# A change to a kernel

A Trainium2 kernel in raw Bass. Each change is traced through the code before it is run; then its result is given, and at the end why.

## The inputs

From the reference program:

~~~python
D_MODEL = 1024
BATCH = 1
SEQ = 256
DEPTH = 2
CHUNK = 64
N_MIXERS = 2
N_A_LAYERS = (DEPTH + 1) // 2
N_B_LAYERS = DEPTH // 2
N_VRES = max(N_B_LAYERS - 1, 0)
PLE_DIM = 256
D_FF = 2816
RMS_EPS = 1e-6
GMLP_BLOCK = 128
GMLP_WIDTH = 2 * D_MODEL
GMLP_GROUPS = 8
GMLP_GROUP_DIM = GMLP_WIDTH // GMLP_GROUPS
LN_EPS = 1e-5
RWKV_HEAD_DIM = 64
RWKV_HEADS = D_MODEL // RWKV_HEAD_DIM
DECAY_LORA = 64
AAA_LORA = 64
MV_LORA = 32
GATE_LORA = 160
GN_EPS = 64e-5
N_MIXERS_2 = 3
D_HEAD = 64
ROT_DIM = D_HEAD // 4
ROPE_THETA = 500000.0
NEG_INF = -1e30
N_NORMS = 8
A_PAIRS = ((128, 1), (512, 4), (2048, 16))
A_HEADS = 8
A_BLOCK = 64
B_HEADS = 16
B_KV_HEADS = 4
B_RADIUS = 128
B_BLOCK = 128
C_HEADS = 16
GRID_W = 64
NA_ROWS = 8
NA_COLS = 16
NA_QC = 16
NA_KC = 2 * NA_QC
_drawn_inputs = setup_inputs
def setup_inputs(seed=0):
    out = dict(first_inputs(seed))
    for name, value in second_inputs(seed + 1).items():
        if name != "x":
            out[name + "_2"] = value
    return out
def setup_inputs(seed=0):
    import zlib
    import numpy as np
    out = dict(_drawn_inputs(seed))
    spreads = {}
    factors = {'b_a0': 2.72, 'b_k_k': 8.0, 'b_sink_2': 8.0}
    for name, (base, spread) in spreads.items():
        noise = np.random.default_rng([zlib.crc32(name.encode()), seed]).standard_normal(out[name].shape)
        drawn = base * np.exp(spread * noise) if base else spread * noise
        out[name] = __import__('jax').numpy.asarray(drawn.astype(out[name].dtype))
    for name, factor in factors.items():
        out[name] = (out[name] * factor).astype(out[name].dtype)
    return out
~~~

## The kernel

This version passes the check below. Parts that the changes do not touch are left out, as marked.

~~~python
from contextlib import ExitStack
import numpy as np
import concourse.bass as bass
from concourse import mybir
F32 = mybir.dt.float32
F32R = mybir.dt.float32r
BF16 = mybir.dt.bfloat16
ALU = mybir.AluOpType
ACT = mybir.ActivationFunctionType
AX = mybir.AxisListType.X
P = 128
T = 2
S = T * P
# ... lines 14 to 28 left out
N_RAW = 3
N_W = 7
STAGES = (("ffn", 0, 0, 0), ("gmlp", 0, 0, 0), ("ffn", 0, 0, 1), ("ple", 0, 0, 0),
# ... lines 32 to 80 left out
    def up(self, *key, by=1):
        assert key not in self.now, (self.name, key)
        self.value += by
        self.now[key] = self.value
        return self.sem, by
    def restart(self):
        self.said, self.now, self.value = self.now, {}, 0
class On:
    def __init__(self, e, final):
        self.e, self.final, self.passed = e, final, {}
    def wait_ge(self, count, *key):
        if self.final:
            value = count.said[key]
            if self.passed.get(count.name, 0) < value:
                self.passed[count.name] = value
                self.e.wait_ge(count.sem, value)
    def wait_all(self, these):
        for count, *key in these:
            self.wait_ge(count, *key)
class Nothing:
    def then_inc(self, *a):
        return self
# ... lines 103 to 106 left out
    def activation(self, *a, **k):
        return self
    def tensor_tensor(self, *a, **k):
        return self
    def tensor_scalar(self, *a, **k):
        return self
    def scalar_tensor_tensor(self, *a, **k):
        return self
# ... lines 115 to 131 left out
        self.at, self.size, self.last = at, (k1 - k0) * n, last
class Layer:
    def __init__(self, nk, blocks, chunks, first, kc=4, pc=2, head=1, tail=1):
# ... lines 135 to 147 left out
        self.first = first
# ... lines 149 to 155 left out
def layers_of(A):
    layers, chunks = {}, []
    def add(n, name, nk, blocks, **k):
        first = sum(len(l.parts) for l in layers.values())
# ... lines 160 to 164 left out
    for n, (kind, block, layer, i) in enumerate(STAGES):
        if kind == "ffn":
            w13, w2 = (("ffn_w13", "ffn_w2"), ("ffn_wi_2", "ffn_wo_2"))[block]
# ... lines 168 to 181 left out
        elif kind == "dilated":
# ... lines 183 to 190 left out
        else:
            wg, wp = (("ple_w_gate", "ple_w_proj"), ("ple_gate_2", "ple_proj_2"))[block]
# ... lines 193 to 195 left out
class Net:
    def __init__(self, nc, A, out, ctx, stages):
# ... lines 198 to 200 left out
        self.last_part = sum(len(l.parts) for (n, _), l in self.layers.items() if n < stages)
        self.all_chunks = sum(1 for c in self.chunks if c[3] < self.last_part)
        def at(name, offset, shape, dt):
            return nc.alloc_sbuf_tensor_at(name, shape, dt, offset=BASE + offset)
# ... lines 205 to 210 left out
        self.GT = at("GT", o, [P, 2, P], F32)
# ... lines 212 to 222 left out
        self.XH = at("XH", o, [P, DK, S], F32R)
        self.XL = at("XL", o + 8192, [P, DK, S], F32R)
# ... lines 225 to 233 left out
        EO = o
# ... lines 235 to 241 left out
        PO = o
        self.PT = at("PT", o, [P, T, PD], F32)
        self.PH = at("PH", o + 2048, [P, PD // P, S], F32R)
        self.PL = at("PL", o + 4096, [P, PD // P, S], F32R)
        o += 6144
# ... lines 247 to 253 stand in the diff
        self.gYL = at("gYL", EO + 16384, [P, 16, S], F32R)
        self.gWR = [self.gW, at("gWR", EO + 28672, [P, 8, P], F32)]
        wide = [P, T, D]
        self.R = at("rR", EO, wide, F32)
        self.K = at("rK", EO + 8192, wide, F32)
# ... lines 259 to 281 left out
        first, second = (RO + ((c0 + i) % N_RAW) * 8192 for i in (1, 2))
# ... lines 283 to 318 left out
        def count(name):
            self.counts.append(Count(ctx.enter_context(nc.semaphore(name)), name))
            return self.counts[-1]
        self.d_raw = [count(f"d_raw{i}") for i in range(N_RAW)]
        self.d_first = count("d_first")
        self.d_bc = [count(f"d_bc{i}") for i in range(3)]
        self.d_h = [count(f"d_h{t}") for t in range(T)]
        self.d_g, self.d_ident, self.d_late, self.d_p = (count(f"d_{x}") for x in ("g", "ident", "late", "p"))
        self.d_out = count("d_out")
        self.d_one = {}
        for x in ("ws", "masks", "cum", "g1", "a1", "w1", "g2", "g2b0", "g2b1", "a2", "w2", "lnx0", "lnx1", "rk0", "rk1",
                  "dil", "dilrope", "gqa", "gqarope", "sink"):
# ... lines 331 to 338 stand in the diff
        self.sc, self.tanh, self.gate, self.gated = (count(x) for x in ("sc", "tanh", "gate", "gated"))
        self.hid_hi, self.hid_lo = count("hid_hi"), count("hid_lo")
        self.weighed, self.msum, self.rstd, self.resid = (count(x) for x in ("weighed", "msum", "rstd", "resid"))
        self.p_hi, self.p_lo, self.embedded, self.gated_e = (count(x) for x in ("p_hi", "p_lo", "embedded", "gated_e"))
        self.product = count("product")
        self.moved = count("moved")
        self.made = count("made")
        self.figured = count("figured")
        self.columns, self.used_columns, self.place = {}, 0, {}
        self.restart()
    def restart(self):
# ... lines 350 to 352 left out
        self.bank_busy = [[] for _ in range(8)]
        self.bc_busy = [[] for _ in range(3)]
        self.last_square = None
    def bank(self, i):
        return self.banks[i // 2][:, (i % 2) * 512:(i % 2) * 512 + 512]
# ... lines 358 to 364 left out
    def gains(self, n):
        kind, block, layer, i = STAGES[n]
        return block, (layer * 8 + NORM_IN[kind][i]) * DK
    def gain_out(self, n):
        kind, block, layer, i = STAGES[n]
        return self.A[("norm_g", "norm_g_2")[block]][layer, NORM_OUT[kind][i]]
    def follows(self, n):
        return n + 1 < len(STAGES) and STAGES[n + 1][0] != "rwkv"
    def pe_keep(self, pe, bank, count):
        for i in range(count):
# ... lines 375 to 382 left out
    def turn_bank(self, pe, key, *until):
        i = 6 + self.n_turns % 2
        self.n_turns += 1
        self.place["turn", key] = i
        return self.take_bank(pe, i, *until)
    def linear(self, pe, n, name, xh, xl, ready, until, during):
        layer = self.layers[n, name]
        step, pairs = 0, {}
        for t, p in layer.order:
# ... lines 392 to 397 left out
            hi = self.wh[p.j % N_W][:, 0:p.size].rearrange("p (k n) -> p k n", n=p.n)
            lo = self.wl[p.j % N_W][:, 0:p.size].rearrange("p (k n) -> p k n", n=p.n)
            pe.wait_ge(self.rounded, p.j)
            pe.wait_ge(self.left, p.j)
            for k in range(p.k0, p.k1):
                step += 1
                during(step)
                pe.wait_all(ready(k, t))
                a, b = xh[:, k, t * P:(t + 1) * P], xl[:, k, t * P:(t + 1) * P]
                h, l = hi[:, k - p.k0, :], lo[:, k - p.k0, :]
                pe.e.matmul(o, a, h, start=(k == 0), stop=False)
                pe.e.matmul(o, a, l, start=False, stop=False)
# ... lines 410 to 416 stand in the diff
            pe.wait_ge(self.resid, n - 1, t, b)
        for i in range(4):
            k = 4 * b + i
# ... lines 420 to 426 stand in the diff
        for i in range(2):
            for t in range(T):
                pe.wait_ge(self.gated, n, b, t)
                m = pe.e.transpose(bank[:, i * S + t * P:i * S + (t + 1) * P],
                                   hid[:, t * FB + i * P:t * FB + (i + 1) * P], self.ident[:, :])
        m.then_inc(*self.turned.up("hid", n, b))
    def pe_turn_next(self, pe, n, name, step):
        layer = self.layers[n, name]
        if self.follows(n) and n + 1 < self.n_stages and layer.tail == 4:
            if step == layer.steps - 2:
                self.pe_turn_x(pe, n + 1, 0, 0)
# ... lines 438 to 444 stand in the diff
            self.pe_turn_x(pe, n, 1, 1)
    def pe_start(self, pe):
        bank = self.turn_bank(pe, "gains", (self.consts, "gains"))
        pe.wait_ge(self.d_ident)
        pe.wait_ge(self.d_g)
        pe.e.transpose(bank[:, 0:P], self.TMP[:, 0, 0, 0:P], self.ident[:, :]).then_inc(*self.turned.up("gains"))
        for b in range(2):
            self.pe_turn_x(pe, 0, 0, b)
    def pe_late(self, pe):
        gs = self.TMP[:, 0, 0, :]
        bank = self.turn_bank(pe, "late", (self.consts, "late"))
# ... lines 456 to 459 left out
    def pe_turn_p(self, pe, n):
        bank = self.turn_bank(pe, ("p", n + 1), (self.p_hi, n + 1), (self.p_lo, n + 1))
# ... lines 462 to 467 left out
    def pe_ffn(self, pe, n):
        second = STAGES[n][3] == 1
        def up(step):
            if n == 0 and step == 4:
                pe.wait_all(self.bank_busy[1])
                self.pe_keep(pe, self.bank(1), 6)
            self.pe_turn_own(pe, n, step)
            if n == 0 and step == 30:
                self.pe_late(pe)
            if second and step == 40:
                self.pe_turn_p(pe, n)
            if step == 32:
                self.pe_turn_hidden(pe, n, 0)
            elif step >= 44 and (step - 44) % 16 == 0:
                self.pe_turn_hidden(pe, n, (step - 44) // 16 + 1)
# ... lines 483 to 486 left out
        self.linear(pe, n, "up", self.XH, self.XL, self.x_ready(n), lambda b, t: [(self.gated, n, b, t)], up)
        self.linear(pe, n, "out", self.AH, self.AL, lambda k, t: [(self.hid_hi, n, k // 2), (self.hid_lo, n, k // 2)],
                    lambda b, t: [(self.weighed, n, 1, t)], down)
    def pe_ple(self, pe, n):
        self.linear(pe, n, "embed", self.PH, self.PL, lambda k, t: [(self.p_hi, n), (self.p_lo, n)],
                    lambda b, t: [(self.embedded, n, b, t)], lambda step: self.pe_turn_own(pe, n, step))
        self.linear(pe, n, "out", self.XH, self.XL, self.x_ready(n), lambda b, t: [(self.tanh, n, b, t)],
# ... lines 494 to 499 left out
    def round(self, act, j):
# ... lines 501 to 505 left out
            act.wait_ge(self.used[1], j - N_W)
        act.e.activation(self.wh[j % N_W][:, 0:p.size], self.raw[p.chunk % N_RAW][:, p.at:p.at + p.size],
                         ACT.Copy).then_inc(*self.rounded.up(j))
    def square(self, act, x, total, *key):
        if self.last_square is not None:
# ... lines 511 to 520 stand in the diff
            if n == 0:
                act.wait_ge(self.d_h[t])
            else:
                act.wait_ge(self.resid, n - 1, t, b)
            self.square(act, self.H[:, t, b * 512:(b + 1) * 512], ss[:, b:b + 1], "x", n, t, b)
    def act_own(self, act, n, i):
# ... lines 527 to 531 left out
        own = STAGES[n][0] == "dilated"
# ... lines 533 to 540 left out
    def act_out(self, act, n):
# ... lines 542 to 544 left out
        for i, p in enumerate(layer.parts):
            tail = i - (len(layer.parts) - layer.tail)
            if STAGES[n][0] == "ffn" and i == 2:
# ... lines 548 to 568 left out
    def before_rwkv(self, n):
        return n + 1 < self.n_stages and STAGES[n + 1][0] == "rwkv"
    def goes_on(self, n):
        return self.follows(n) and n + 1 < self.n_stages
    def act_start(self, act):
        act.e.dma_start(self.ident[:, :], self.A["c_ident"]).then_inc(*self.d_ident.up(by=16))
        act.wait_ge(self.turned, "gains")
        act.e.activation(self.GT[:, 0, :], self.bank(self.place["turn", "gains"])[:, 0:P], ACT.Copy).then_inc(
            *self.consts.up("gains"))
# ... lines 578 to 584 left out
    def act_late(self, act):
        bank = self.bank(self.place["turn", "late"])
        act.wait_ge(self.turned, "late")
        act.e.activation(self.GT[:, 1, :], bank[:, 0:P], ACT.Copy).then_inc(*self.consts.up("gains2"))
        act.e.activation(self.MT[:, 0:56], bank[:, P:P + 56], ACT.Copy).then_inc(*self.consts.up("late"))
    def act_hidden(self, act, n, b):
        bank = self.bank(self.place["turn", ("hid", n, b)])
        act.wait_ge(self.turned, "hid", n, b)
        act.e.activation(self.AH[:, 2 * b:2 * b + 2, :], bank.rearrange("p (k s) -> p k s", k=2), ACT.Copy).then_inc(
            *self.hid_hi.up(n, b))
    def act_p(self, act, n):
        bank = self.bank(self.place["turn", ("p", n + 1)])
        act.wait_ge(self.turned, "p", n + 1)
        act.e.activation(self.PH[:, :, :], bank.rearrange("p (k s) -> p k s", k=2), ACT.Copy).then_inc(
            *self.p_hi.up(n + 1))
    def act_ffn(self, act, n):
        layer = self.layers[n, "up"]
        sc = self.cols(2 * T, "sc", n)
        for i, p in enumerate(layer.parts):
# ... lines 604 to 606 left out
            if STAGES[n][3] == 1 and i == 9:
# ... lines 608 to 613 left out
            if i % 4 == 3:
                b = i // 4
                for t in range(T):
# ... lines 617 to 620 left out
                    act.e.activation(self.att[b % 3][:, t * FB:(t + 1) * FB], self.pair((n, "up", b))[t][:, 0:FB],
                                     ACT.Tanh, scale=sc[:, t:t + 1]).then_inc(*self.tanh.up(n, b, t))
        self.act_out(act, n)
    def act_ple(self, act, n):
        layer = self.layers[n, "embed"]
        for i, p in enumerate(layer.parts):
# ... lines 627 to 630 left out
            for t in range(T):
                act.wait_ge(self.used[t], layer.end[i])
                act.wait_ge(self.resid, n - 1, t, 1)
                act.e.activation(self.TMP[:, t, i, 0:512], self.pair((n, "embed", i))[t], ACT.Copy).then_inc(
# ... lines 635 to 652 left out
    def act_gate(self, act, n, b, t):
# ... lines 654 to 660 left out
        act.e.activation(th[:, :], self.pair((n, "out", b))[t], ACT.Tanh, scale=hr[:, t:t + 1]).then_inc(
# ... lines 662 to 664 left out
    def leave(self, dve, j):
        if j >= self.last_part:
            return
        p = self.parts[j]
        dve.wait_ge(self.rounded, j)
# ... lines 670 to 698 stand in the diff
        if n and i == 0:
            self.dve_x(dve, n, 1)
            if self.goes_on(n - 1):
                self.leave(dve, self.layers[n - 1, "out"].parts[-1].j + N_W)
    def dve_weigh(self, dve, n, b, t, y):
        g = self.place["bc", ("gain", n)]
        dve.wait_ge(self.d_bc[g], "gain", n)
        if STAGES[n][0] != "ple":
# ... lines 707 to 729 left out
    def weight(self, n):
        kind = STAGES[n][0]
        return (0.5 if kind == "ple" else 1.0), (0.5 if kind == "ffn" else 1.0)
    def dve_out(self, dve, n):
        layer = self.layers[n, "out"]
        half = len(layer.parts) // 2
        first = len(layer.parts) - layer.tail
        for i, p in enumerate(layer.parts):
            if STAGES[n][0] == "ffn" and i == 2:
# ... lines 739 to 752 left out
                for p in layer.parts[first:first + 2]:
                    self.leave(dve, p.j + N_W)
        if self.before_rwkv(n):
            return
        for p in layer.parts[max(first, half):-1] if self.goes_on(n) else layer.parts[max(first, half):]:
# ... lines 758 to 765 stand in the diff
        self.leave(dve, 1)
        self.dve_x(dve, 0, 1)
        for j in range(2, N_W):
            self.leave(dve, j)
    def dve_hidden(self, dve, n, b):
        bank = self.bank(self.place["turn", ("hid", n, b)])
        hi, lo = (x[:, 2 * b:2 * b + 2, :] for x in (self.AH, self.AL))
        dve.wait_ge(self.hid_hi, n, b)
        dve.e.tensor_tensor(lo, bank.rearrange("p (k s) -> p k s", k=2), hi.bitcast(F32), ALU.subtract).then_inc(
            *self.hid_lo.up(n, b))
    def dve_p(self, dve, n):
        bank = self.bank(self.place["turn", ("p", n + 1)])
        dve.wait_ge(self.p_hi, n + 1)
        dve.e.tensor_tensor(self.PL[:, :, :], bank.rearrange("p (k s) -> p k s", k=2), self.PH[:, :, :].bitcast(F32),
                            ALU.subtract).then_inc(*self.p_lo.up(n + 1))
    def dve_ffn(self, dve, n):
        layer = self.layers[n, "up"]
        sc = self.cols(2 * T, "sc", n)
        for i, p in enumerate(layer.parts):
            self.dve_own(dve, n, i)
            if STAGES[n][3] == 1 and i == 9:
# ... lines 787 to 837 left out
    def rsqrt(self, pool, x, scale, eps, *key):
        pool.e.tensor_scalar(x, x, scale, eps, ALU.mult, ALU.add).then_inc(*self.rs.up("eps", *key))
# ... lines 840 to 849 left out
    def pool_gain(self, pool, n):
        i = self.spread(pool, self.gain_out(n), "gain", n)
        self.bc_busy[i] = [(self.weighed, n, 1, 1)]
    def pool_out(self, pool, n):
# ... lines 854 to 860 left out
        split = STAGES[n][0] == "dilated"
# ... lines 862 to 883 left out
    def pool_ffn(self, pool, n):
        _, block, layer, i = STAGES[n]
        rs, sc = self.cols(T, "rs", n), self.cols(2 * T, "sc", n)
        if i == 1:
            if n > 3:
                pool.wait_ge(self.turned, "p", self.before_p(n))
            pool.e.dma_start(self.PT[:, :, :], self.A[("p", "p_2")[block]][layer, 0].rearrange(
# ... lines 891 to 898 left out
    def before_p(self, n):
        return max(m + 1 for m in range(n) if STAGES[m][0] == "ffn" and STAGES[m][3] == 1)
# ... lines 901 to 907 left out
    def load(self, sp, c):
        src, k, n, _ = self.chunks[c]
        to = self.raw[c % N_RAW][:, 0:k * n].rearrange("p (k n) -> p k n", k=k)
# ... lines 911 to 914 left out
        if c == 0:
            to = to.rearrange("p k (s n) -> p k s n", s=2)
            for i, (k0, s) in enumerate(((0, 0), (0, 1), (2, 0), (2, 1))):
                signal = self.d_first.up(s, by=16) if k0 == 0 else self.d_raw[0].up(*(("half", 0), (0,))[s], by=16)
                sp.e.dma_start(to[:, k0:k0 + 2, s, :], src[:, k0:k0 + 2, s, :]).then_inc(*signal)
            return
        if len(src.shape) == 4:
            to = to.rearrange("p k (s n) -> p k s n", s=2)
            sp.e.dma_start(to[:, :, 0, :], src[:, :, 0, :]).then_inc(*self.d_raw[c % N_RAW].up("half", c, by=16))
            to, src = to[:, :, 1, :], src[:, :, 1, :]
        sp.e.dma_start(to, src).then_inc(*self.d_raw[c % N_RAW].up(c, by=16))
# ... lines 926 to 954 left out
    def pe_gmlp(self, pe, n):
        def during(step):
            self.pe_turn_own(pe, n, step)
            if step == 24:
                for q in range(2):
                    bank = self.turn_bank(pe, ("ws", q), (self.moved, "ws", q))
# ... lines 961 to 966 left out
            for c in range(3):
                if step == 16 * (5 + c) + (5, 2, 2)[c]:
                    self.pe_gmlp_mix(pe, c)
                turn = 16 * (5 + c) + (12, 10, 10)[c]
                if step in (turn, turn + 1):
# ... lines 972 to 993 left out
        bank = self.turn_bank(pe, ("y", q), (self.moved, "y", q), (self.made, "yl", q))
# ... lines 995 to 1001 left out
    def act_gmlp(self, act, n):
# ... lines 1003 to 1005 left out
        for i, p in enumerate(layer.parts):
            self.act_own(act, n, i)
            if i == 5:
                for q in range(2):
                    act.wait_ge(self.turned, "ws", q)
                    act.e.activation(self.gW[:, 4 * q:4 * q + 4, :], self.bank(self.place["turn", ("ws", q)]).rearrange(
                        "p (g i) -> p g i", g=4), ACT.Copy).then_inc(*self.moved.up("ws", q))
# ... lines 1013 to 1043 left out
    def act_gmlp_turned(self, act, c):
        for q in (2 * c, 2 * c + 1):
            act.wait_ge(self.turned, "y", q)
            act.e.activation(self.gYH[:, 2 * q:2 * q + 2, :], self.bank(self.place["turn", ("y", q)]).rearrange(
                "p (k s) -> p k s", k=2), ACT.Copy).then_inc(*self.moved.up("y", q))
# ... lines 1049 to 1079 left out
    def dve_gmlp_gated(self, dve, g2):
        bs, pair = self.MT[:, 48:56], self.pair(("mix", g2))
        dve.wait_ge(self.consts, "late")
# ... lines 1083 to 1090 left out
    def dve_gmlp_turned(self, dve, c):
        for q in (2 * c, 2 * c + 1):
            dve.wait_ge(self.moved, "y", q)
            dve.e.tensor_tensor(self.gYL[:, 2 * q:2 * q + 2, :], self.bank(self.place["turn", ("y", q)]).rearrange(
                "p (k s) -> p k s", k=2), self.gYH[:, 2 * q:2 * q + 2, :].bitcast(F32), ALU.subtract).then_inc(
# ... lines 1096 to 1142 left out
    def dve_rope(self, dve, x, heads, RP, TR, loads, key, free):
        for t in range(T):
# ... lines 1145 to 1150 left out
            for i, (y, z) in enumerate(((a, cs), (b, sn), (b, cs), (a, sn))):
                dve.e.tensor_tensor(tr[i], y, z, ALU.mult).then_inc(*self.made.up("turn", key, t, i))
            dve.wait_ge(self.made, "turn", key, t, 3)
            dve.e.tensor_tensor(a, tr[0], tr[1], ALU.subtract).then_inc(*self.made.up("turned0", key, t))
            dve.e.tensor_tensor(b, tr[2], tr[3], ALU.add).then_inc(*self.made.up("turned", key, t))
            free = [(self.made, "turned", key, t)]
    DIL_FIRST = 27
    def pe_dilated(self, pe, n):
        first = self.n_pairs
        def turn(b):
# ... lines 1161 to 1195 left out
        bank = self.turn_bank(pe, "rsp", (self.moved, "rsp"))
# ... lines 1197 to 1256 left out
    def act_dilated(self, act, n):
        layer = self.layers[n, "in"]
        rs = self.cols(T, "rsp", n)
        def take(b):
            for t in range(T):
                to = self.dVD[:, t, b - 6, :] if b >= 6 else self.TMP[:, t, b % 2, 0:512]
# ... lines 1263 to 1268 left out
                act.e.activation(to, self.pair((n, "in", b))[t], ACT.Copy, scale=rs[:, t:t + 1]).then_inc(
                    *self.moved.up("qkv", b, t))
        first, last = self.DIL_FIRST, len(layer.parts)
        for i, p in enumerate(layer.parts[:first]):
            self.act_own(act, n, i)
            if i == 1:
                act.e.activation(self.dCP[:, :].rearrange("p (c b) -> p c b", c=4), self.ident[:, :].rearrange(
                    "p (b c) -> p c b", c=4), ACT.Copy).then_inc(*self.moved.up("dcp"))
            if i == 3:
                act.wait_ge(self.product, "rsp")
                act.e.activation(rs, self.bank(self.place["turn", "rsp"])[:, 0:T], ACT.Copy).then_inc(
# ... lines 1280 to 1283 left out
        for k in range(first, last + 1):
# ... lines 1285 to 1293 left out
            if 1 <= i <= 8:
                for u in range(2):
                    act.wait_ge(self.turned, "dpt", i - 1)
                    act.e.activation(self.dPT[i - 1][:, u, :], self.bank(self.place["turn", ("dpt", i - 1, u)]),
                                     ACT.Copy).then_inc(*self.moved.up("dpt", i - 1, u))
        for t in range(T):
            act.wait_ge(self.product, "o", t)
            for e in range(2):
                act.e.activation(self.dil_out(self.XH, t, e), self.dil_sum(t, e), ACT.Copy).then_inc(
# ... lines 1303 to 1331 left out
    def dve_dilated(self, dve, n):
        layer = self.layers[n, "in"]
        loads = [(self.d_one["dilrope"],)]
        first, last = self.DIL_FIRST, len(layer.parts)
# ... lines 1336 to 1356 left out
        for t in range(T):
            for e in range(2):
                dve.wait_ge(self.moved, "o", t, e)
                dve.e.tensor_tensor(self.dil_out(self.XL, t, e), self.dil_sum(t, e), self.dil_out(self.XH, t, e).bitcast(F32),
                                    ALU.subtract).then_inc(*self.made.up("o", t, e))
# ... lines 1362 to 1399 left out
    def dve_dil_qk(self, dve, b):
        to = self.dQT if b < 3 else self.dKT
# ... lines 1402 to 1404 left out
            dve.e.tensor_copy(to[:, c:c + 2, :], self.bank(self.place["turn", ("qk", b, p)]).rearrange(
                "p (i s) -> p i s", i=2)).then_inc(*self.made.up("qk", b, p))
# ... lines 1407 to 1413 left out
    def pe_gqa(self, pe, n):
        first = self.n_pairs % 3
        def turn(b):
# ... lines 1417 to 1489 left out
        bank = self.take_bank(pe, k, (self.moved, "go", i), (self.made, "go", i))
# ... lines 1491 to 1497 left out
    def act_gqa(self, act, n):
        layer = self.layers[n, "in"]
        rs = self.cols(T, "rs", n)
        def take(b):
            to = self.qKT if b == 0 else self.qQT
            for p in (0, 2):
                act.wait_ge(self.turned, "gqk", b, p)
                c = p if b == 0 else 4 * (b - 1) + p
                act.e.activation(to[:, c:c + 2, :], self.bank(self.place["turn", ("gqk", b, p)]).rearrange(
                    "p (i s) -> p i s", i=2), ACT.Copy).then_inc(*self.moved.up("qk", b, p))
        for i, p in enumerate(layer.parts):
# ... lines 1509 to 1524 left out
            if i % 4 == 3:
                b = i // 4
                c = (2, 0, 1)[b]
                for t in range(T):
                    act.wait_ge(self.used[t], layer.end[b])
                    act.wait_ge(self.rs, n, T - 1)
                    act.e.activation(self.qQS[:, t, c * 512:(c + 1) * 512], self.pair((n, "in", b))[t], ACT.Copy,
                                     scale=rs[:, t:t + 1]).then_inc(*self.moved.up("gqkv", b, t))
# ... lines 1533 to 1546 left out
    def act_gqa_turned(self, act, i):
# ... lines 1548 to 1550 left out
        act.e.activation(self.qPT[i % 2][:, 1, :, :], self.bank(self.place["turn", ("gpt", i, 1)]).rearrange(
            "p (j n) -> p j n", n=P), ACT.Copy).then_inc(*self.moved.up("gpt", i))
    def act_gqa_out(self, act, i):
        kv, t = i // 2, i % 2
        act.wait_ge(self.product, "go", i)
        act.e.activation(self.XH[:, 2 * kv:2 * kv + 2, t * P:(t + 1) * P], self.bank(
            self.place["go", i])[:, 0:S].rearrange("p (a s) -> p a s", a=2), ACT.Copy).then_inc(*self.moved.up("go", i))
# ... lines 1558 to 1606 left out
        dve.e.tensor_copy(self.qPT[i % 2][:, 0, :, :], self.bank(self.place["turn", ("gpt", i, 0)]).rearrange(
            "p (j n) -> p j n", n=P)).then_inc(*self.made.up("gpt", i))
    def dve_gqa_out(self, dve, i):
        kv, t = i // 2, i % 2
        hi, lo = (x[:, 2 * kv:2 * kv + 2, t * P:(t + 1) * P] for x in (self.XH, self.XL))
        dve.wait_ge(self.moved, "go", i)
        dve.e.tensor_tensor(lo, self.bank(self.place["go", i])[:, 0:S].rearrange("p (a s) -> p a s", a=2),
                            hi.bitcast(F32), ALU.subtract).then_inc(*self.made.up("go", i))
    def dve_gqa_top(self, dve, n, i):
# ... lines 1616 to 1632 left out
        dve.e.tensor_tensor(es.rearrange("p (b a) -> p b a", b=2), sk, mx.rearrange("p (b a) -> p b a", b=2),
                            ALU.subtract).then_inc(*self.made.up("sink", i))
# ... lines 1635 to 1663 left out
        bank = self.turn_bank(pe, ("h", t, q), (self.made, "ht", t, q))
# ... lines 1665 to 1732 left out
    def act_normed(self, act, t):
        act.wait_ge(self.rs, "h", t)
        act.e.activation(self.hn[:, t, :], self.H[:, t, :], ACT.Copy, scale=self.cols(T, "hss")[:, t:t + 1]).then_inc(
            *self.moved.up("hn", t))
    def act_mixed(self, act, m, t, q):
        act.wait_ge(self.made, "mixed", m, t, q)
        act.e.activation(self.rwkv_input(m)[0][:, 4 * q:4 * q + 4, t * P:(t + 1) * P], self.mixed(m, t, q).rearrange(
            "p (k s) -> p k s", k=4), ACT.Copy).then_inc(*self.moved.up("xm", m, t, q))
    def act_rwkv_in(self, act, n):
# ... lines 1742 to 1748 left out
        for name, to in (("k", self.K), ("r", self.R), ("v", self.VV)):
            layer = self.layers[n, name]
            for i, p in enumerate(layer.parts):
# ... lines 1752 to 1758 left out
                if i % 4 == 3:
                    for t in range(T):
                        act.wait_ge(self.used[t], layer.end[p.b])
                        act.e.activation(to[:, t, p.b * 512:(p.b + 1) * 512], self.pair((n, name, p.b))[t], ACT.Copy).then_inc(
                            *self.moved.up(name, p.b, t))
    def act_beside_k(self, act, i):
# ... lines 1765 to 1771 left out
        if i == 7:
# ... lines 1773 to 1776 left out
            act.e.activation(th[0:32, 1, 0:S], self.bank(7)[0:32, 0:S], ACT.Tanh, scale=0.5).then_inc(
# ... lines 1778 to 1780 left out
            act.e.activation(th[0:32, 1, 0:S], th[0:32, 1, 0:S], ACT.Copy, scale=0.5, bias=0.5).then_inc(
# ... lines 1782 to 1798 left out
    def act_rates(self, act, b, t):
        for which, to in (("a", self.AA), ("w", self.LW)):
            x = to[:, t, b * 512:(b + 1) * 512]
            act.wait_ge(self.made, "sig", which, b, t)
            act.e.activation(x, x, ACT.Tanh, scale=0.5).then_inc(*self.moved.up("sig", which, b, t))
        for which, to, f in (("a", self.AA, 0.5), ("w", self.LW, -0.5 * EXP_HALF)):
            x = to[:, t, b * 512:(b + 1) * 512]
            act.wait_ge(self.moved, "sig", which, b, t)
            act.e.activation(x, x, ACT.Copy, scale=f, bias=f).then_inc(
                *self.moved.up("aa" if which == "a" else "lw", *(() if (b, t) == (1, 1) else (b, t))))
    def act_beside_v(self, act, i):
        if i == 0:
            self.act_rates(act, 1, 1)
        if 1 <= i < 5:
            b, t = divmod(i - 1, 2)
            act.wait_ge(self.product, "lora2", "g", b, t)
            act.e.activation(self.GG[:, t, b * 512:(b + 1) * 512], self.bank(6 + t), ACT.Copy).then_inc(
# ... lines 1816 to 1818 left out
    def act_decay(self, act, t, b, to):
# ... lines 1820 to 1826 left out
        act.e.activation(to[0], banks[0], ACT.Exp).then_inc(*self.moved.up("e1", t, b))
        act.e.activation(to[1], banks[0], ACT.Exp, scale=-1.0).then_inc(*self.moved.up("e2", t, b))
        act.wait_ge(self.product, "decay", t, b, 1)
        act.e.activation(to[2], banks[1], ACT.Exp).then_inc(*self.moved.up("decay", t, b))
# ... lines 1831 to 1835 left out
    def dve_turned_h(self, dve, n, t, q):
        HT, DX = self.HT, self.DX
        block, c = self.gains(n)
        g = self.GT[:, block, c + 4 * q:c + 4 * q + 4].unsqueeze(2).broadcast_to([P, 4, P])
        k, at = slice(4 * q, 4 * q + 4), t * P
        dve.wait_ge(self.turned, "h", t, q)
        dve.e.tensor_tensor(HT[:, k, at:at + P], self.bank(self.place["turn", ("h", t, q)]).rearrange("p (k s) -> p k s", k=4),
                            g, ALU.mult).then_inc(*self.made.up("ht", t, q))
# ... lines 1844 to 1847 left out
        first = max(at, 1)
        dve.e.tensor_tensor(DX[:, k, first:at + P], HT[:, k, first - 1:at + P - 1], HT[:, k, first:at + P],
                            ALU.subtract).then_inc(*self.made.up("dx", t, q))
    def dve_mix(self, dve, m, t, q):
        i = 4 * (1, 0, 2).index(m) + 2 * t + q if m < 2 else 0
        to, at = self.mixed(m, t, q).rearrange("p (k s) -> p k s", k=4), slice(t * P, (t + 1) * P)
        dve.wait_ge(self.made, "dx", t, q)
        dve.wait_ge(self.consts, "late")
# ... lines 1856 to 1868 left out
    def dve_mix_low(self, dve, m, t, q):
        hi, lo = (x[:, 4 * q:4 * q + 4, t * P:(t + 1) * P] for x in self.rwkv_input(m))
        dve.wait_ge(self.moved, "xm", m, t, q)
        dve.e.tensor_tensor(lo, self.mixed(m, t, q).rearrange("p (k s) -> p k s", k=4), hi.bitcast(F32),
                            ALU.subtract).then_inc(*self.made.up("xm", m, t, q))
# ... lines 1874 to 1880 left out
        first = self.layers[n, "k"].parts[0].j
# ... lines 1882 to 1899 left out
    def dve_mix_small(self, dve, which, k0, k1):
        m, to = {"g": (5, 0), "w": (3, 1), "a": (4, 0)}[which]
# ... lines 1902 to 1934 left out
        for part, (which, to) in enumerate((("a", self.AA), ("w", self.LW))):
# ... lines 1936 to 1984 left out
    def dve_unit(self, dve, t):
# ... lines 1986 to 1988 left out
        dve.e.tensor_tensor(self.per_head(KK[:, t, :]), self.per_head(KK[:, t, :]),
                            inv.unsqueeze(2).broadcast_to([P, NH, HD]), ALU.mult).then_inc(*self.made.up("unitk", t))
# ... lines 1991 to 1993 left out
        c, at = slice(h * 512, (h + 1) * 512), 64 + 16 * t + 8 * h
# ... lines 1995 to 2000 left out
    def dve_decay(self, dve, t, b, es):
        c = slice(b * 512, (b + 1) * 512)
        R, K, AA, KK = (x[:, t, c] for x in (self.R, self.K, self.AA, self.KK))
# ... lines 2004 to 2067 left out
    def scan_steps(self):
# ... lines 2069 to 2083 left out
        side = {1: [("state", 1), ("bonus", 0, 0), ("bonus", 0, 1)], 2: [("yo", 0)], 3: [("centre", 0, 0)],
                4: [("square", 0, 0), ("centre", 0, 1)], 5: [("var", 0, 0), ("square", 0, 1), ("gain", 0, 0)]}
# ... lines 2086 to 2088 left out
        steps += [("fin", 1, 0), ("var", 0, 1), ("gain", 0, 1), ("fin", 1, 1), ("scale", 0, 0), ("add", 0, 0),
                  ("scale", 0, 1), ("add", 0, 1), ("seen", 2), ("turn", 0, 0), ("turn", 0, 1), ("state", 2)]
        return steps
    SCAN_TAIL = (("seen", 3), ("part", 6), ("yo", 1), ("centre", 1, 0), ("square", 1, 0), ("centre", 1, 1), ("var", 1, 0),
                 ("square", 1, 1), ("gain", 1, 0), ("var", 1, 1), ("gain", 1, 1), ("scale", 1, 0), ("add", 1, 0),
                 ("scale", 1, 1), ("turn", 1, 0), ("add", 1, 1), ("turn", 1, 1))
    SCAN_BESIDE = {2: (("seen", 3), ("yo", 1)), 13: (("turn", 1, 0),), 17: (("turn", 1, 1),)}
# ... lines 2096 to 2107 left out
    def pe_rwkv_scan(self, pe, n):
# ... lines 2109 to 2116 left out
        self.linear(pe, n, "out", self.XH, self.XL, lambda k, t: [(self.moved, "ro", t, k // 4), (self.made, "ro", t, k // 4)],
                    lambda b, t: [(self.weighed, n, 1, t)], during)
    def pe_scan(self, pe, kind, *a):
# ... lines 2120 to 2137 left out
        elif kind == "turn":
# ... lines 2139 to 2145 left out
    def pe_scan_decays(self, pe, i):
        bank, _ = self.scan_pair(pe, ("scl", i), (self.moved, "scl", i))
# ... lines 2148 to 2162 left out
    def pe_scan_gram(self, pe, t, o):
# ... lines 2164 to 2173 left out
        for i, name in enumerate(("lm", "kr")):
            banks = self.scan_pair(pe, (name, t, o), (self.made, name, t, o))
            for r in range(4):
                for e, x in self.UNITS:
                    h, toks = self.HALF[x], slice(e * HD, e * HD + HD)
                    m = pe.e.matmul(banks[x][self.HALF[e], r * P:(r + 1) * P].rearrange("p (i n) -> p i n", i=2),
                                    B[h, r, i, toks], A[h, 4 * o + r, 0:2, toks], start=True, stop=True)
# ... lines 2181 to 2187 stand in the diff
        for r in range(4):
            for e, x in self.UNITS:
                h, at = self.HALF[e], (2 * r + x) * HD
                m = pe.e.matmul(banks[e][h, at:at + HD], self.KR0[o][h, r, x, :], self.VV[h, t, self.scan_head(o, r, x)],
                                start=True, stop=True)
        m.then_inc(*self.product.up("krv", t, o))
    def pe_scan_level_a(self, pe, t, o, lv):
        L, Y = self.sL[o], self.sY[o]
        bank, _ = self.scan_pair(pe, ("x", t, o, lv), (self.moved, "x", t, o, lv))
# ... lines 2197 to 2238 left out
        S = self.sS[c % 2]
# ... lines 2240 to 2299 left out
    def pe_scan_turn_out(self, pe, t, q):
        bank = self.turn_bank(pe, ("ro", t, q), (self.moved, "ro", t, q), (self.made, "ro", t, q))
# ... lines 2302 to 2306 left out
    def act_rwkv_scan(self, act, n):
        act.wait_ge(self.used[1], self.layers[n, "v"].end[1])
        act.wait_ge(self.made, "kd", 1)
        for kind, *a in self.scan_steps() + list(self.SCAN_TAIL):
            if kind == "tt":
# ... lines 2312 to 2315 left out
                act.e.activation(self.TT01[t][:, 4 * o:4 * o + 4, :, :].rearrange("p r i n -> p i r n"),
                                 self.scan_banks("tt", t, o, 0).rearrange("p (i r n) -> p i r n", i=2, r=4),
                                 ACT.Copy).then_inc(*self.moved.up("tt", t, o))
# ... lines 2319 to 2321 left out
            elif kind == "level_a":
# ... lines 2323 to 2326 left out
                act.e.activation(self.sX[o][:, :, :], self.scan_banks("x", t, o, lv)[:, 0:512].rearrange(
                    "p (r n) -> p r n", r=4), ACT.Copy).then_inc(*self.moved.up("x", t, o, lv))
            elif kind == "fin":
                t, o = a
                act.wait_ge(self.product, "bt", t, o)
                act.e.activation(self.TT01[t][:, 4 * o:4 * o + 4, 0, :].rearrange("p r (e n) -> p e r n", e=2),
                                 self.scan_banks("bt", t, o).rearrange("p (e c) -> p e c", e=2)[:, :, 0:256].rearrange(
                                     "p e (r n) -> p e r n", r=4), ACT.Copy).then_inc(*self.moved.up("bt", t, o))
                self.act_scan_halves(act, "sa0", "sa0", t, o)
            elif kind == "yo" and a == [0]:
                t, = a
                act.wait_ge(self.product, "yo", t)
                for o in range(2):
                    to = self.R[:, t, o * 512:(o + 1) * 512].rearrange("p (r x n) -> p x r n", r=4, x=2)
                    act.e.activation(to, self.scan_banks("yo", t).rearrange("p (x r n) -> p x r n", x=2, r=8)[
                        :, :, 4 * o:4 * o + 4, :], ACT.Copy).then_inc(*self.moved.up("yo", t, o))
# ... lines 2343 to 2355 left out
            elif kind == "turn":
                t, q = a
                act.wait_ge(self.turned, "ro", t, q)
                act.e.activation(self.XH[:, 4 * q:4 * q + 4, t * P:(t + 1) * P], self.bank(
                    self.place["turn", ("ro", t, q)]).rearrange("p (k s) -> p k s", k=4), ACT.Copy).then_inc(
                    *self.moved.up("ro", t, q))
        self.act_out(act, n)
    def act_scan_halves(self, act, of, to, t, o):
        act.wait_ge(self.product, of, t, o)
        for e in range(2):
            h = self.HALF[e]
            act.e.activation(self.sA[t][h, 4 * o:4 * o + 4, :, :].rearrange("p r x n -> p (r x n)"),
                             self.scan_banks(of, t, o)[h, e * 512:(e + 1) * 512], ACT.Copy).then_inc(
                *self.moved.up(to, t, o, e))
    def dve_rwkv_scan(self, dve, n):
        dve.wait_ge(self.d_one["masks"])
        for kind, *a in self.scan_steps() + list(self.SCAN_TAIL):
# ... lines 2373 to 2415 left out
            elif kind == "turn":
                t, q = a
                hi, lo = (x[:, 4 * q:4 * q + 4, t * P:(t + 1) * P] for x in (self.XH, self.XL))
                dve.wait_ge(self.moved, "ro", t, q)
                dve.e.tensor_tensor(lo, self.bank(self.place["turn", ("ro", t, q)]).rearrange("p (k s) -> p k s", k=4),
                                    hi.bitcast(F32), ALU.subtract).then_inc(*self.made.up("ro", t, q))
# ... lines 2422 to 2449 left out
        S, N = self.sS[c % 2], self.sS[(c + 1) % 2]
# ... lines 2451 to 2474 left out
    def dve_scan_norm(self, dve, kind, t, h):
# ... lines 2476 to 2478 left out
        x, sq, at = self.R[:, t, c], self.K[:, t, c], 16 * t + 8 * h
        mean, var = self.rSM[:, 128 + at:136 + at], self.rSM[:, 160 + at:168 + at]
        if kind == "centre":
# ... lines 2482 to 2492 left out
            dve.e.tensor_tensor(x.rearrange("p (r x n) -> p r x n", r=4, x=2), y, mean.rearrange(
                "p (r x) -> p r x", x=2).unsqueeze(3).broadcast_to([P, 4, 2, HD]), ALU.subtract).then_inc(
# ... lines 2495 to 2513 left out
    def pool_rwkv_scan(self, pool):
        pool.wait_ge(self.d_one["masks"])
        for kind, *a in self.scan_steps() + list(self.SCAN_TAIL):
            if kind == "gram":
# ... lines 2518 to 2523 left out
                pool.e.tensor_copy(self.sY[o][:, :, :, :].rearrange("p r x n -> p (r x) n"), self.rMK[:, 3, :].unsqueeze(
                    1).broadcast_to([P, 8, HD])).then_inc(*self.figured.up("yinit", t, o))
            elif kind == "bonus":
# ... lines 2527 to 2534 left out
                pool.e.tensor_tensor(self.per_head(bn), self.per_head(self.VV[:, t, c]), self.rSM[:, at:at + 8].unsqueeze(
                    2).broadcast_to([P, 8, HD]), ALU.mult).then_inc(*self.figured.up("bonus", t, h))
# ... lines 2537 to 2617 left out
def program(nc, A, out, stages=len(STAGES)):
    with ExitStack() as ctx:
# ... lines 2620 to 2623 left out
        block = ctx.enter_context(nc.Block())
# ... lines 2625 to 2650 left out
~~~

## The check

Each version is built for the chip and then run in the instruction-level simulator with its race detector on. The run must end, and the outputs must be finite and agree with the reference within bounds. A version can fail by a data race, a semaphore race, a deadlock, NaN or inf, wrong values, a read of memory that it has not written, or a refusal by the build. The simulator fills memory that was never written with NaN and refuses most reads of bytes that still belong to an earlier tile.

## Change 1, to the kernel above

~~~diff
--- before.py
+++ after.py
@@ -247,7 +247,6 @@
         self.MT = at("MT", o, [P, 64], F32)
         self.AH = at("AH", EO, [P, FF // P, S], F32R)
         self.AL = at("AL", EO + FF // P * S * 4, [P, FF // P, S], F32R)
-        self.CT = [at(f"CT{i}", EO + 54784 + 2048 * i, [P, 4, P], F32) for i in range(2)]
         self.gU = at("gU", EO + 32768, [P, T, 2048], F32)
         self.gW = at("gW", EO + 32768 + 16384, [P, 8, P], F32)
         self.gYH = at("gYH", EO, [P, 16, S], F32R)
@@ -331,8 +330,7 @@
             self.d_one[x] = count(f"d_{x}")
         self.rounded, self.left = count("rounded"), count("left")
         self.used = [count(f"used{t}") for t in range(T)]
-        self.turned, self.x_scaled, self.x_hi, self.x_lo = (
-            count(x) for x in ("turned", "x_scaled", "x_hi", "x_lo"))
+        self.turned, self.x_hi, self.x_lo = (count(x) for x in ("turned", "x_hi", "x_lo"))
         self.squared, self.rs = count("squared"), count("rs")
         self.neg = count("neg")
         self.consts = count("consts")
@@ -410,7 +408,7 @@
                 m = pe.e.matmul(o, b, h, start=False, stop=(k == layer.nk - 1))
             m.then_inc(*self.used[t].up(p.j))
     def pe_turn_x(self, pe, n, t, b):
-        bank = self.turn_bank(pe, ("x", n, t, b), (self.x_scaled, n, t, b))
+        bank = self.turn_bank(pe, ("x", n, t, b), (self.x_lo, n, t, 4 * b + 3))
         if n == 0:
             pe.wait_ge(self.d_h[t])
         else:
@@ -420,7 +418,7 @@
             m = pe.e.transpose(bank[:, i * P:(i + 1) * P], self.H[:, t, k * P:(k + 1) * P], self.ident[:, :])
         m.then_inc(*self.turned.up("x", n, t, b))
     def x_ready(self, n):
-        return lambda k, t: [(self.x_hi, n, t, k // 4), (self.x_lo, n, t, k // 4)]
+        return lambda k, t: [(self.x_hi, n, t, k), (self.x_lo, n, t, k)]
     def pe_turn_hidden(self, pe, n, b):
         bank = self.turn_bank(pe, ("hid", n, b), (self.hid_hi, n, b), (self.hid_lo, n, b))
         hid = self.att[b % 3]
@@ -438,7 +436,7 @@
             if step == layer.steps - 1:
                 self.pe_turn_x(pe, n + 1, 0, 1)
     def pe_turn_own(self, pe, n, step):
-        first = 6 if n else 2
+        first = 2 if n == 0 else 8 if STAGES[n - 1][0] == "ple" else 6
         if step == first:
             self.pe_turn_x(pe, n, 1, 0)
         if step == first + 1:
@@ -511,10 +509,20 @@
             act.wait_ge(self.squared, *self.last_square)
         act.e.activation(self.JUNK[:, 0:x.shape[-1]], x, ACT.Square, accum_out=total).then_inc(*self.squared.up(*key))
         self.last_square = key
+    def x_parts(self, n, t, k):
+        block, c = self.gains(n)
+        turned = self.bank(self.place["turn", ("x", n, t, k // 4)])[:, (k % 4) * P:(k % 4 + 1) * P]
+        to = [x[:, k, t * P:(t + 1) * P] for x in (self.XH, self.XL)]
+        if STAGES[n][0] == "dilated":
+            turned = turned.rearrange("p (b c) -> p c b", c=4)
+            to = [x.rearrange("p (c b) -> p c b", c=4) for x in to]
+        return turned, self.GT[:, block, c + k:c + k + 1], *to
     def act_x_hi(self, act, n, t, b):
-        act.wait_ge(self.x_scaled, n, t, b)
-        act.e.activation(self.XH[:, 4 * b:4 * b + 4, t * P:(t + 1) * P], self.CT[b][:, :, :], ACT.Copy).then_inc(
-            *self.x_hi.up(n, t, b))
+        act.wait_ge(self.consts, "gains" if self.gains(n)[0] == 0 else "gains2")
+        act.wait_ge(self.turned, "x", n, t, b)
+        for k in range(4 * b, 4 * b + 4):
+            turned, gain, hi, _ = self.x_parts(n, t, k)
+            act.e.activation(hi, turned, ACT.Copy, scale=gain).then_inc(*self.x_hi.up(n, t, k))
     def act_norm(self, act, n, t):
         ss = self.cols(2, "ss", n, t)
         for b in range(2):
@@ -670,29 +678,15 @@
         self.wait_raw(dve, p)
         dve.e.tensor_tensor(self.wl[j % N_W][:, 0:p.size], self.raw[p.chunk % N_RAW][:, p.at:p.at + p.size],
                             self.wh[j % N_W][:, 0:p.size].bitcast(F32), ALU.subtract).then_inc(*self.left.up(j))
-    def dve_x_scale(self, dve, n, t, b):
-        block, c = self.gains(n)
-        bank = self.bank(self.place["turn", ("x", n, t, b)])
-        g = self.GT[:, block, c + 4 * b:c + 4 * b + 4].unsqueeze(2).broadcast_to([P, 4, P])
-        dve.wait_ge(self.consts, "gains" if block == 0 else "gains2")
+    def dve_x_lo(self, dve, n, t, b):
+        dve.wait_ge(self.consts, "gains" if self.gains(n)[0] == 0 else "gains2")
         dve.wait_ge(self.turned, "x", n, t, b)
-        if t == 1:
-            dve.wait_ge(self.x_lo, n, 0, b)
-        if STAGES[n][0] == "dilated":
-            dve.e.tensor_tensor(self.CT[b][:, :, :].rearrange("p k (c b) -> p k c b", c=4), bank.rearrange(
-                "p (k b c) -> p k c b", k=4, c=4),
-                self.GT[:, block, c + 4 * b:c + 4 * b + 4].unsqueeze(2).unsqueeze(2).broadcast_to([P, 4, 4, 32]),
-                ALU.mult).then_inc(*self.x_scaled.up(n, t, b))
-            return
-        dve.e.tensor_tensor(self.CT[b][:, :, :], bank.rearrange("p (k s) -> p k s", k=4), g, ALU.mult).then_inc(
-            *self.x_scaled.up(n, t, b))
-    def dve_x_lo(self, dve, n, t, b):
-        hi, lo = (x[:, 4 * b:4 * b + 4, t * P:(t + 1) * P] for x in (self.XH, self.XL))
-        dve.wait_ge(self.x_hi, n, t, b)
-        dve.e.tensor_tensor(lo, self.CT[b][:, :, :], hi.bitcast(F32), ALU.subtract).then_inc(*self.x_lo.up(n, t, b))
+        for k in range(4 * b, 4 * b + 4):
+            turned, gain, hi, lo = self.x_parts(n, t, k)
+            dve.wait_ge(self.x_hi, n, t, k)
+            dve.e.scalar_tensor_tensor(lo, turned, gain, hi.bitcast(F32), ALU.mult, ALU.subtract).then_inc(
+                *self.x_lo.up(n, t, k))
     def dve_x(self, dve, n, t):
-        for b in range(2):
-            self.dve_x_scale(dve, n, t, b)
         for b in range(2):
             self.dve_x_lo(dve, n, t, b)
     def dve_own(self, dve, n, i):
@@ -758,8 +752,6 @@
             self.leave(dve, p.j + N_W)
     def dve_start(self, dve):
         dve.e.memset(self.NEG[:, :], -0.5).then_inc(*self.neg.up())
-        for b in range(2):
-            self.dve_x_scale(dve, 0, 0, b)
         self.dve_x_lo(dve, 0, 0, 0)
         self.leave(dve, 0)
         self.dve_x_lo(dve, 0, 0, 1)
@@ -2181,7 +2173,7 @@
             m.then_inc(*self.product.up(name, t, o))
     def pe_scan_krv(self, pe, t, o):
         banks = self.scan_pair(pe, ("krv", t, o), (self.moved, "rh", t, o, 1))
-        if (t, o) in ((0, 1), (1, 0)):
+        if o == 1:
             self.pe_keep(pe, banks[0], 6 - t)
         pe.wait_ge(self.made, "kr0", t, o)
         pe.wait_ge(self.moved, "v", 1, 1)
~~~

### Trace

1. The hunks in order.
- `CT` (two SBUF buffers at `EO + 54784`) goes.
- The semaphore count `x_scaled` goes; `x_hi` and `x_lo` stay.
- `pe_turn_x` now holds its bank until `(self.x_lo, n, t, 4 * b + 3)`.
- `x_ready` uses key `k` in place of `k // 4`.
- `pe_turn_own` starts at step 8 after a "ple" stage.
- `x_parts` is new: a 128-column slice of the turn bank, one gain column of `GT`, and slices of `XH` and `XL`.
- `act_x_hi` becomes four activations, from PSUM with a scale.
- `dve_x_scale` goes, and `dve_x_lo` becomes four `scalar_tensor_tensor` from PSUM.
- `dve_start` loses its scales.
- `pe_scan_krv` calls `pe_keep` for `o == 1`.

2. Does anything still use `CT` or `x_scaled`? The printed users were `dve_x_scale`, `dve_x_lo`, `act_x_hi` and `pe_turn_x`, and all are rewritten. `dve_start` and `dve_x` lose their calls. Removing a buffer frees space and moves nothing, because offsets are explicit. No dangling name shows in the printed lines.

3. Keys: do the increments match the waits? For n=0, t=0, b=0 the activations raise `x_hi` for (0,0,0) to (0,0,3); b=1 raises (0,0,4) to (0,0,7). `x_ready` asks for (n,t,k) with k from 0 to 7. `pe_turn_x` asks for k = 3 or 7. Each key is raised once, so `assert key not in self.now` holds. DVE raises `x_lo` in ascending order, so the last slice's count covers the first three. The keys agree.

4. Are the new operands legal? `act.e.activation(hi, turned, ACT.Copy, scale=gain)` takes a `[P, 1]` scale from `GT`, as the passing code does with `scale=rs[:, t:t + 1]`. `scalar_tensor_tensor(lo, turned, gain, hi.bitcast(F32), ...)` has one PSUM tensor input, one SBUF tensor and a pointer scalar, within VectorE's limit of one PSUM tensor. All start at partition 0. The dummy engine class has both methods. Nothing is refused here.

5. Does the dilated permutation survive? The old code wrote `CT` as "p k (c b)" from the bank as "p (k b c)". The new `turned.rearrange("p (b c) -> p c b", c=4)` has shape [128, 4, 32], and the outputs are viewed as "p (c b) -> p c b" with the same shape. Element (c,b) takes token 4b+c in both versions. Values: hi is the rounded product, lo is the product minus hi. The sense of ALU.subtract after ALU.mult gives `turned*gain - hi`, the right sign.

6. Who writes `GT` before ACT reads it? ACT itself, in `act_start` and `act_late`. `act_x_hi` waits on `consts` "gains" or "gains2", and DVE waits likewise. The old wait sat in `dve_x_scale` and now stands in both readers.

7. With `x_scaled` gone, can ACT overwrite `XH` early? It now waits on `turned` for (n,t,b), which follows `pe.wait_ge(self.resid, n - 1, t, b)`. That residual follows the earlier stage's output for that t. Columns `t * P:(t + 1) * P` are separate per t. The wait for `x_lo` of t=0 in `dve_x_scale` goes too, but that wait existed to protect `CT[b]`, which is gone.

8. Do the longer bank holds deadlock? Turns alternate banks 6 and 7. At the start: gains takes 6, x(0,0,0) takes 7, x(0,0,1) takes 6 after "gains" is consumed. At step 2 x(0,1,0) wants bank 7 and waits for `x_lo` (0,0,3); DVE makes this first in `dve_start`. At step 3 x(0,1,1) wants bank 6 and waits for (0,0,7), made after `leave(0)`, whose printed wait for ACT's rounding involves no PE step. ACT's start order stands in lines left out.

In a middle stage, step 7 wants the bank of x(n,0,1) and waits for `x_lo` (n,0,7). DVE makes t=0's slices without any later PE turn. The holds close no cycle in the printed lines.

9. Is step 8 or 9 too late after "ple"? The order of parts is in left-out lines. With four steps a part and two parts for k = 0 to 7, t=1 would begin no sooner than step 9 in an order compatible with the old turns at 6 and 7. `during(step)` runs before `pe.wait_all(ready(k, t))`, so turns at 8 and 9 precede the ready wait of step 9. The exact order is not printed; no fault can be shown.

10. Now the bank itself. For n=0, t=0, b=0 the four slices are columns 0-127, 128-255, 256-383 and 384-511 of bank 7, all one 2 KiB bank, all 128 partitions. ACT issues four activations with no wait between them. DVE runs `dve.wait_ge(self.x_hi, n, t, k)` then reads slice k. When x_hi(0,0,0) fires, DVE may begin reading columns 0-127 of bank 7. Which line keeps ACT from reading columns 128-255 of bank 7 meanwhile? ACT's next instruction has no wait on `x_lo`, and its only waits come before the loop.

For k=1 and k=2 the same overlap exists: DVE at k, ACT at k+1 or beyond. Only k=3 is clear of its own bank's activations, since its wait is for the last of them.

11. Does a pair of reads matter? The Trainium skill's page "PSUM — Partial Sum Buffer" says two engines on one bank and 32-partition quadrant at once raise `PSUM_COLLISION`, reads against reads included, and disjoint columns do not help. It also says colliding readers mostly get wrong data. The old flow read the bank by DVE alone and put the product into SBUF. Elsewhere, `act_hidden` reads a whole bank in one instruction and `dve_hidden` waits for it, so those two never overlap. The new loop lacks that shape. The overlap arises from the handshake itself: DVE is released precisely when ACT is free to start the next slice.

12. Could ACT be stalled by something else between slices? Its four activations stand adjacent in the loop, each raising its own semaphore and waiting on none. A DVE delayed beyond all four would escape, but no line orders that. In `dve_start` the first thing after a memset is `dve_x_lo(0,0,0)`, so DVE is waiting ready at the first slice.

13. `pe_scan_krv`: `o == 1` selects (0,1) and (1,1), with `6 - t` giving 6 and 5 keep-warm matmuls. They write `banks[0]` after `scan_pair` has taken it and before the real matmuls with `start=True`. Same engine, same pair, and in `banks[0]` one row tile; it closes.

14. Weighing. Keys, operands, the permutation, the removed buffer and the bank holds all close as far as printed. The remaining fault is the unordered ACT and DVE reads of one turn bank, met at the very first turn of stage 0. By the skill's rule it is a PSUM bank conflict. The doubt is whether the race detector counts two reads of disjoint columns; if it does not, the version should pass. The forecast is a bank conflict reported as a data race.

Verdict before the run: it fails with a data race (chance of passing: 45 in 100).

### Result

The version failed with a data race.

~~~text
PsumBankConflict: PSUM bank conflict (core 0): DVE READ(bank3) and the earlier Activation READ(bank3) both use PSUM bank 7, partitions 0-31, and nothing orders them: the earlier instruction is Activation instruction #6 and engine DVE is only synchronized with Activation instructions through #3.
Prior Instruction I-16081 : ACT Activation out=[dt.float32r@XH_71_set+768:[[2048, 128], [1, 128]]] in=[dt.float32@bank3_set+896:[[1024, 128], [1, 128]], 0, dt.float32@GT_52_set+3:[[256, 128], [1, 1]], 0] func=ActivationFunctionType.Copy  update:S[x_hi]++1
Current Instruction I-19504 : DVE TensorScalarPtr wait:S[x_hi]>=1 out=[dt.float32r@XL_72_set:[[2048, 128], [1, 128]]] in=[dt.float32@bank3_set+512:[[1024, 128], [1, 128]], dt.float32@GT_52_set:[[256, 128], [1, 1]], dt.float32@XH_71_set:[[2048, 128], [1, 128]]] op0=AluOpType.mult reverse0=False op1=AluOpType.subtract reverse1=False apply_transpose=False is_tensor_scalar_addr=False is_scalar_tensor_tensor=True is_tensor_tensor_scan=False negate_second_output=False  update:S[x_lo]++1
~~~

## Trying a fix

Steps 10 to 12 found this: DVE, released by `x_hi` >= 1, reads slice 0 of PSUM bank 7 while Activation #6 may read slice 3 (`XH` +768, `GT` +3). DVE must wait for the bank's last activation, key `4 * b + 3`; only `dve_x_lo` holds this early release.

~~~diff
--- before.py
+++ after.py
@@ -684,5 +684,5 @@
         for k in range(4 * b, 4 * b + 4):
             turned, gain, hi, lo = self.x_parts(n, t, k)
-            dve.wait_ge(self.x_hi, n, t, k)
+            dve.wait_ge(self.x_hi, n, t, 4 * b + 3)
             dve.e.scalar_tensor_tensor(lo, turned, gain, hi.bitcast(F32), ALU.mult, ALU.subtract).then_inc(
                 *self.x_lo.up(n, t, k))
~~~

ACT's four activations wait on nothing from DVE inside the loop, so the later release closes no cycle, and it puts every ACT read of the bank before the first DVE read. PE still holds the bank until the last `x_lo`. The space and the counts stay as they are. What remains is a second fault hidden behind the first, in the later bank turns, the move to step 8 or the changed `pe_keep`, whose helpers are left out. Chance of passing: 85 in 100.

The patched version passed the check.

The patch cures the fault in the simulator; the patched version was not run on a chip. It gives up the overlap of ACT and DVE within one bank and keeps PE's release by slice. The cause's "only `dve_x_lo`" holds for no more than the printed lines: `dve_dilated` also waits by part with `dve.wait_ge(self.moved, "o", t, e)`, and the banks of `dil_sum` are left out. The run shows no conflict there. The step 8 turns and `pe_keep` hunks were not tested alone.

## Why change 1 failed

The rule stands in the Trainium skill's page "PSUM — Partial Sum Buffer" and in the message: it counts bank and partitions, not columns, and two reads are included. Before the change DVE alone read this bank, and ACT read the product from `CT` in SBUF. The page measured ScalarE and VectorE reads of one bank and quadrant, overlapping in time, as raising `PSUM_COLLISION` with mostly wrong data. This kernel was not run on a chip.

The trace in hindsight. Steps 10 and 11 decided it, and both hold. One count is false: step 9 gives four steps a part and two parts for k = 0 to 7. The printed `if i % 4 == 3` with `b = i // 4` in `act_ffn` and `act_gqa` makes it four parts of two k, so two steps for each t and part. The old turns at 6 and 7 then rule out a start of t=1 only before step 7, not before step 9; that the turns at 8 and 9 are in time is borne out by the patched version alone. Step 12 is false where it has each activation "raising its own semaphore": all four raise the one semaphore of `x_hi`, each under its own key, as `S[x_hi]` in the message shows. The finding does not turn on that.

The doubt in step 14, whether the detector counts two reads of disjoint columns, is settled: it does. The message also confirms bank 7 for the first x turn, as step 8 counted.

Step 9 rests on the left-out order of parts, step 8 on the left-out start order of ACT, and step 13 on the left-out body of `pe_keep`. The patched version keeps those changes and passes the check. The trace named no second fault.

To carry over. When one engine's access to a PSUM bank is split into slices with a semaphore increment each, and a second engine accesses the same bank and quadrant, check that every slice is ordered against every access of the second engine, as by a wait for the last slice: accesses to disjoint columns of one bank and quadrant still conflict, reads against reads included.
